# A change to a kernel

A Trainium2 kernel in raw Bass. Each change is traced through the code before it is run; then its result is given, and at the end why.

## The inputs

From the reference program:

~~~python
D_MODEL = 1024
BATCH = 1
SEQ = 512
DEPTH = 2
CHUNK = 64
LEFT_CHUNKS = 8
BAND = LEFT_CHUNKS + 1
N_HEADS = 16
HEAD_DIM = D_MODEL // N_HEADS
D_ATT = N_HEADS * HEAD_DIM
REL_CLIP = 128
N_REL = 2 * REL_CLIP + 1
D_RNN = ((4 * D_MODEL // 3 + 127) // 128) * 128
RNN_BLOCKS = 16
RNN_BLOCK_DIM = D_RNN // RNN_BLOCKS
CONV_WIDTH = 4
LRU_C = 8.0
D_FF = ((8 * D_MODEL // 3 + 127) // 128) * 128
EPS = 1e-6
IN_SPLITS = (D_RNN, 2 * D_RNN, 2 * D_RNN + D_ATT, 2 * D_RNN + 2 * D_ATT,
             2 * D_RNN + 3 * D_ATT, 2 * D_RNN + 3 * D_ATT + D_MODEL)
D_IN = 2 * D_RNN + 3 * D_ATT + 2 * D_MODEL
kernel_name = "hybrid_rglru_chunkattn_macaron"
_drawn_inputs = setup_inputs
def setup_inputs(seed: int = 0) -> dict:
    key = jax.random.key(seed)
    ks = jax.random.split(key, 32)
    nrm = lambda k, shape, scale: jax.random.normal(k, shape, jnp.float32) * scale
    gain = lambda k, shape: 1.0 + 0.02 * jax.random.normal(k, shape, jnp.float32)
    u = jax.random.uniform(ks[9], (DEPTH, D_RNN), jnp.float32, minval=0.9, maxval=0.999)
    a0 = u ** (1.0 / LRU_C)
    return {
        "x": nrm(ks[0], (BATCH, SEQ, D_MODEL), 1.0),
        "norm_ffn1": gain(ks[1], (DEPTH, D_MODEL)),
        "ffn1_w_gate": nrm(ks[2], (DEPTH, D_MODEL, D_FF), D_MODEL ** -0.5),
        "ffn1_w_up": nrm(ks[3], (DEPTH, D_MODEL, D_FF), D_MODEL ** -0.5),
        "ffn1_w_down": nrm(ks[4], (DEPTH, D_FF, D_MODEL), D_FF ** -0.5),
        "norm_mix": gain(ks[5], (DEPTH, D_MODEL)),
        "w_in": nrm(ks[6], (DEPTH, D_MODEL, D_IN), D_MODEL ** -0.5),
        "gate_bias": nrm(ks[7], (DEPTH, 2 * D_MODEL), 0.01),
        "conv_w": nrm(ks[8], (DEPTH, CONV_WIDTH, D_RNN), CONV_WIDTH ** -0.5),
        "conv_b": nrm(ks[10], (DEPTH, D_RNN), 0.01),
        "rg_w_a": nrm(ks[11], (DEPTH, RNN_BLOCKS, RNN_BLOCK_DIM, RNN_BLOCK_DIM), RNN_BLOCK_DIM ** -0.5),
        "rg_b_a": nrm(ks[12], (DEPTH, D_RNN), 0.01),
        "rg_w_x": nrm(ks[13], (DEPTH, RNN_BLOCKS, RNN_BLOCK_DIM, RNN_BLOCK_DIM), RNN_BLOCK_DIM ** -0.5),
        "rg_b_x": nrm(ks[14], (DEPTH, D_RNN), 0.01),
        "rg_lambda": jnp.log(a0) - jnp.log1p(-a0),
        "w_up_a": nrm(ks[15], (DEPTH, D_RNN, D_MODEL), D_RNN ** -0.5),
        "q_gain": gain(ks[16], (DEPTH, HEAD_DIM)),
        "k_gain": gain(ks[17], (DEPTH, HEAD_DIM)),
        "rel_table": nrm(ks[18], (DEPTH, N_HEADS, N_REL), 0.1),
        "w_up_b": nrm(ks[19], (DEPTH, D_ATT, D_MODEL), D_ATT ** -0.5),
        "w_out": nrm(ks[20], (DEPTH, D_MODEL, D_MODEL), D_MODEL ** -0.5),
        "norm_ffn2": gain(ks[21], (DEPTH, D_MODEL)),
        "ffn2_w_gate": nrm(ks[22], (DEPTH, D_MODEL, D_FF), D_MODEL ** -0.5),
        "ffn2_w_up": nrm(ks[23], (DEPTH, D_MODEL, D_FF), D_MODEL ** -0.5),
        "ffn2_w_down": nrm(ks[24], (DEPTH, D_FF, D_MODEL), D_FF ** -0.5),
    }
def setup_inputs(seed=0):
    import zlib
    import numpy as np
    out = dict(_drawn_inputs(seed))
    spreads = {}
    factors = {'norm_ffn1': 4.392,
     'norm_mix': 5.79,
     'gate_bias': 8.0,
     'rg_b_a': 23.293,
     'rg_b_x': 8.0,
     'q_gain': 8.0,
     'k_gain': 8.0,
     'rel_table': 7.362,
     'norm_ffn2': 4.984,
     'conv_b': 3.129}
    for name, (base, spread) in spreads.items():
        noise = np.random.default_rng([zlib.crc32(name.encode()), seed]).standard_normal(out[name].shape)
        drawn = base * np.exp(spread * noise) if base else spread * noise
        out[name] = __import__('jax').numpy.asarray(drawn.astype(out[name].dtype))
    for name, factor in factors.items():
        out[name] = (out[name] * factor).astype(out[name].dtype)
    return out
~~~

## The kernel

This version passes the check below. Parts that the changes do not touch are left out, as marked.

~~~python
from contextlib import ExitStack
import numpy as np
import concourse.bass as bass
from concourse import mybir
F32, F32R = mybir.dt.float32, mybir.dt.float32r
ACT, ALU = mybir.ActivationFunctionType, mybir.AluOpType
P = 128
D, S, DEPTH = 1024, 512, 2
HEADS, HD, CHUNK = 16, 64, 64
REL_CLIP, CONV, LRU_C, EPS = 128, 4, 8.0, 1e-6
RNN = ((4 * D // 3 + P - 1) // P) * P
RB = RNN // 16
FF = ((8 * D // 3 + P - 1) // P) * P
KD, KR, KF, KS = D // P, RNN // P, FF // P, S // P
PAIR = 2 * P
TURNS = FF // PAIR
SLOTS, AHEAD = 4, 3
HALF = S // 2
# ... lines 19 to 25 stand in the diff
IDLE_TURNS = (16, 4)
CW = 4 * PAIR
XR0, YR0, Q0 = 0, RNN, 2 * RNN
K0, V0, G0 = Q0 + D, Q0 + 2 * D, Q0 + 3 * D
NB = RNN // RB
REST, MAIN = P - RB, KR
GROUPS = [[0, 1], [2, 3], [4, 5, 11], [6, 7, 12, 13], [8, 14, 9, 15, 10]]
GATED = [b for group in GROUPS for b in group]
HELD = 4
ORDER = np.concatenate([np.r_[t * RB:(t + 1) * RB, MAIN * RB + t * REST:MAIN * RB + (t + 1) * REST] for t in range(KR)])
def pieces(b):
    first, last = (b - MAIN) * RB, (b - MAIN + 1) * RB
    return [(t, RB + max(first - t * REST, 0), RB + min(last - t * REST, REST), max(t * REST - first, 0))
            for t in range(first // REST, (last - 1) // REST + 1)]
def rest_of(t):
    return [b for b in range(MAIN, NB) if any(p[0] == t for p in pieces(b))]
def moved(l, b, step):
    turn = (b - MAIN) % step
    return 16 * (sum(len(pieces(n)) for n in range(MAIN + turn, b + 1, step))
                 + l * sum(len(pieces(n)) for n in range(MAIN + turn, NB, step)))
def gates_through(l, b):
    return l * 2 * NB + 2 * (GATED.index(b) + 1)
G8 = [(0, 4), (4, 8)]
G22 = [(0, 4), (4, 8), (8, 12), (12, 16), (16, 20), (20, 22)]
G11A = [(0, 4), (4, 8), (8, 11)]
# ... lines 51 to 57 stand in the diff
def ring_at(l, f):
    return l * CHUNKS + f * (FFN_CHUNKS + MIX_CHUNKS)
PAR, NPAR = {}, 0
for _name, _n in (("ffn1_next", KD), ("mix", KD), ("ffn2", KD), ("gate", 2 * KD), ("conv_w", CONV * KR),
                  ("conv_b", KR), ("b_a", NB), ("b_x", NB), ("lam", KR), ("q_gain", 1), ("k_gain", 1)):
    PAR[_name] = NPAR
    NPAR += _n
RELW = 2 * REL_CLIP + 1
RELPAD = 3 * P - 1
RELROW = 5 * P
SCRATCH = 2048
# ... lines 69 to 84 left out
    def step(self, sem, by=1):
        self.all[self.names[id(sem)]].n += by
# ... lines 87 to 89 left out
    def now(self, sem, back=0):
        self.step(sem, -back)
        v = self.all[self.names[id(sem)]].n
        self.step(sem, back)
        return v
    def next(self, sem, by=1):
        self.step(sem, by)
        return self.now(sem)
def trunk(nc, x_in, w_gate1, w_up1, w_down1, w_in, rg_band, w_up_a, w_up_b, w_out, w_gate2, w_up2, w_down2,
# ... lines 99 to 102 left out
    with ctx:
        def sb(name, shape, dt=F32):
            return ctx.enter_context(nc.sbuf_tensor(name, shape, dt))
        def views(*parts):
            made = []
            with ExitStack() as scope:
                for n, (name, shape, dt) in enumerate(parts):
                    made.append(scope.enter_context(nc.sbuf_tensor(name, shape, dt)))
            return made
# ... lines 112 to 125 left out
        h_hi, h_lo = views(("h_hi", [P, KD, S], F32R), ("h_lo", [P, KD, S], F32R))
        y_tok, = views(("y_tok", [P, KS, D], F32))
        sb("h_and_y_tok", [P, 2, KD, S])
        raw = sb("raw", [P, SLOTS, CW])
        whi, wlo = sb("whi", [P, SLOTS, CW], F32R), sb("wlo", [P, SLOTS, CW], F32R)
        tmp = sb("tmp", [P, 2, S])
        square = sb("square", [P, 2, S])
        rstd = square[:, 0, :]
        rstd_mix = sb("rstd_mix", [P, S])
        square_hi, square_lo = sb("square_hi", [P, 2, S], F32R), sb("square_lo", [P, 2, S], F32R)
        R = KR * S
        act_hi, act_lo, gate, _ = views(("act_hi", [P, KF, S], F32R), ("act_lo", [P, KF, S], F32R),
                                        ("gate", [P, 2, S], F32), ("pad_f", [P, 2048 - 8], F32))
# ... lines 139 to 147 stand in the diff
        u2, s1 = square[:, 1, :], rstd_mix[:, :]
        u, u_parts, _, rest_u = views(("u", [P, KR, S], F32), ("u_parts", [P, 2, KR, S], F32R),
                                      ("pad_r_gate", [P, R], F32), ("rest_u", [P, 2, 2, S], F32R))
        _, i_and_r = views(("pad_u", [P, 2 * R], F32), ("i_and_r", [P, 2, KR, S], F32))
        u_hi, u_lo = u_parts[:, 0, :, :], u_parts[:, 1, :, :]
        i_gate, r = i_and_r[:, 0, :, :], i_and_r[:, 1, :, :]
        block_u = [square_hi, square_lo, rest_u[:, 0, :, :], rest_u[:, 1, :, :]]
        block_gates = [tmp, square]
        _, scan, y = views(("pad_a", [P, R], F32), ("scan", [P, KR, S], F32), ("y", [P, KR, S], F32))
        ya_hi, _, ya_lo = views(("ya_hi", [P, KR, S], F32R), ("pad_b", [P, 2 * R], F32), ("ya_lo", [P, KR, S], F32R))
        TRI, N = P * (KS * (KS + 1) // 2), KD * S
        q, k, ya_out, gb_out, v, p0, p1, pt0, band2, pt1_tail = views(
# ... lines 160 to 162 left out
        o_hi, o_lo = views(("o_hi", [P, KD, S], F32R), ("o_lo", [P, KD, S], F32R))
        _, m_hi, m_lo = views(("pad_h", [P, 4 * N], F32), ("m_hi", [P, KD, S], F32R), ("m_lo", [P, KD, S], F32R))
        x_tok, _, rel_t = views(("x_tok", [P, KS, D], F32), ("pad_r", [P, 4 * N + KS * D + 3 * TRI - KS * D], F32),
# ... lines 166 to 172 left out
        hi_made, lo_made, chunk_begun = sem("hi_made"), sem("lo_made"), sem("chunk_begun")
        raw_loaded = [sem(f"raw_loaded{s}") for s in range(SLOTS)]
        for_act, for_dve = sem("for_act"), sem("for_dve")
        bank_read = [sem(f"bank_read{b}") for b in range(8)]
        silu_made = sem("silu_made")
# ... lines 178 to 197 left out
        counted = {
            "hi_made": hi_made, "lo_made": lo_made, "chunk_begun": chunk_begun, "for_act": for_act,
            "silu_made": silu_made, "for_dve": for_dve, "square_made": square_made, "square_used": square_used, "square_split": square_split, "norm_hi": norm_hi, "norm_split": norm_split,
# ... lines 201 to 214 left out
        product, sum_made, sum_lo = sem("product"), sem("sum_made"), sem("sum_lo")
        held_loaded = [sem(f"held_loaded{n}") for n in range(4)]
        gate_scaled = sem("gate_scaled")
        t_step, t_made, t_high, t_split = sem("t_step"), sem("t_made"), sem("t_high"), sem("t_split")
        counted.update({"product": product, "sum_made": sum_made, "sum_lo": sum_lo, "gate_scaled": gate_scaled,
# ... lines 220 to 232 left out
        STARTS = {"lo_made": SLOTS}
# ... lines 234 to 237 left out
        def laid(kind, *banks):
            return {(kind, t): b for t, b in enumerate(banks)}
# ... lines 240 to 247 left out
        def score_at(t, e, i):
            b = {3: 2 * e + 1, 2: 2 * e, 1: TURN_BANK[2][e] if t else 2 * e + 1, 0: 2 * e}[i]
            at = 3 * P if i == 0 and t else 0
            return b, slice(at, at + (i + 1) * P)
        block = ctx.enter_context(nc.Block())
        @block.sync
        def _(sp):
            C = counts()
            place = [0]
            lows = [SLOTS]
            low_of_slot = [0] * SLOTS
            def load(src, shape, held=P, low=None):
                s = place[0] % SLOTS
                place[0] += 1
                if low_of_slot[s]:
                    sp.wait_ge(lo_made, low_of_slot[s])
                if low is None:
                    lows[0] += 1
                    low = lows[0]
                low_of_slot[s] = low
                n = int(np.prod(shape))
                dst = raw[0:held, s, 0:n].rearrange("p (a b) -> p a b", a=shape[0])
                sp.dma_start(dst, src).then_inc(raw_loaded[s], 16)
            def rows(w, kt):
                return w.rearrange("l (k p) n -> p (l k) n", p=P)
            def pairs(w, kt, l, col, n_pairs, groups):
                v_ = rows(w, kt)
                for j in range(n_pairs):
                    for a, b in (groups[j] if isinstance(groups[0], list) else groups):
                        load(v_[:, bass.ds(l * kt + a, b - a), col + j * PAIR:col + (j + 1) * PAIR], (b - a, PAIR))
            def ffn(w_gate, w_up, w_down, l, f, behind_first=None):
                g_, u_ = rows(w_gate, KD), rows(w_up, KD)
                if behind_first:
                    for w, (a, b), parts in ((g_, G8[0], (0, 1)), (u_, G8[0], (2,)), (g_, G8[1], ()), (u_, G8[1], ())):
                        load(w[:, bass.ds(l * KD + a, b - a), 0:PAIR], (b - a, PAIR))
                        for part in parts:
                            behind_first(part)
                else:
                    for w in (g_, u_):
                        for a, b in G8:
                            load(w[:, bass.ds(l * KD + a, b - a), 0:PAIR], (b - a, PAIR))
                def held(n, dst, j, g):
                    a, b = G8[g]
                    sp.dma_start(dst.rearrange("p (a b) -> p a b", a=b - a),
                                 g_[:, bass.ds(l * KD + a, b - a), j * PAIR:(j + 1) * PAIR]
# ... lines 293 to 301 stand in the diff
                    held(2, w_a22[:, :], j + 1, 1)
# ... lines 303 to 311 stand in the diff
                sp.wait_ge(u_split, l * KR + pieces(b)[-1][0] + 1)
                if b - MAIN >= HELD:
                    sp.wait_ge(for_act, KD + gates_through(l, b - HELD))
                for t, first, last, to in pieces(b):
                    sp.dma_start(block_u[slot][to:to + last - first, :, :].bitcast(F32),
                                 u_parts[first:last, :, t, :].bitcast(F32)).then_inc(u_moved[slot], 16)
            def gates_move(l, b):
                sp.wait_ge(gate_made, gates_through(l, b))
                for t, first_row, last_row, to in pieces(b):
                    sp.dma_start(i_and_r[first_row:last_row, :, t, :],
                                 block_gates[(b - MAIN) % 2][to:to + last_row - first_row, :, :]
                                 ).then_inc(gates_moved[(b - MAIN) % 2], 16)
            def x_in_tiles(part):
                x_t = x_in.rearrange("b (t p) d -> p (b t) d", p=P)
                at = slice(X_PARTS[part][0] * P, X_PARTS[part][1] * P)
                for n in range(2):
                    toks = slice(n * KS // 2, (n + 1) * KS // 2)
                    sp.dma_start(x_tok[:, toks, at], x_t[:, toks, at]).then_inc(x_loaded[2 * part + n], 16)
            for l in range(DEPTH):
                final = l == DEPTH - 1
                if l:
                    sp.wait_ge(par_free, l)
                    sp.dma_start(par[:, :].rearrange("p (a n) -> p a n", a=1),
                                 params.rearrange("l p n -> p l n")[:, bass.ds(l, 1), :]).then_inc(par_loaded, 16)
# ... lines 336 to 338 left out
                def gate_weights(n):
                    first = 2 * RB * sum(len(group) for group in GROUPS[:n])
                    last = first + 2 * RB * len(GROUPS[n])
                    load(bands[:, bass.ds(l, 1), first:last], (1, last - first), RB)
                def half_pair(base, j, g):
                    a, b = G8[g]
                    load(win[:, bass.ds(l * KD + a, b - a), base + j * PAIR:base + (j + 1) * PAIR], (b - a, PAIR))
                def last_tile(base):
                    load(win[:, bass.ds(l * KD, KD), base + (KR - 1) * P:base + KR * P], (KD, P))
                pairs(w_in, KD, l, XR0, 3, G8)
                gate_weights(0)
                pairs(w_in, KD, l, XR0 + 3 * PAIR, 1, G8)
                gate_weights(1)
                pairs(w_in, KD, l, XR0 + 4 * PAIR, 1, G8)
# ... lines 353 to 375 left out
                pairs(w_in, KD, l, G0, KD // 2, G8)
                pairs(w_up_a, KR, l, 0, KD // 2, UP_A)
                pairs(w_in, KD, l, Q0, KD, G8)
                sp.wait_ge(band_masked, C.next(band_masked))
                sp.wait_ge(rel_stored, 32)
                def band_of(head):
                    n = head % BANDS_HELD
                    rows_ = rel_band[:, :, :].rearrange("h p n -> p h n")[:, bass.ds(l * HEADS + head, 1), :]
                    for p_, w_ in ((0, S - CHUNK), (CHUNK, S)):
                        sp.dma_start(bias_of[n][p_:p_ + CHUNK, 0:w_].rearrange("p (a n) -> p a n", a=1),
# ... lines 386 to 388 left out
                for half in range(2):
                    for a in range(0, KD, 2):
                        load(win[:, bass.ds(l * KD + a, 2), V0 + half * S:V0 + (half + 1) * S], (2, S))
                up_b = rows(w_up_b, KD)
                for t in range(KD + 1):
                    if t < KD:
                        load(win[:, bass.ds(l * KD, KD), G0 + (KD + t) * P:G0 + (KD + t + 1) * P], (KD, P))
                    else:
                        load(up_b[:, bass.ds(l * KD, 4), 0:PAIR], (4, PAIR))
                    if t >= 2:
                        sp.wait_ge(exp_made, C.next(exp_made, 2 * KS))
# ... lines 400 to 402 left out
                load(up_b[:, bass.ds(l * KD + 4, 4), 0:PAIR], (4, PAIR))
                for j in range(1, KD // 2):
                    for a, b in G8:
                        load(up_b[:, bass.ds(l * KD + a, b - a), j * PAIR:(j + 1) * PAIR], (b - a, PAIR))
                pairs(w_out, KD, l, 0, KD // 2, G8)
# ... lines 408 to 410 left out
            for c, (a, b) in enumerate(ENDS):
                for n in range(2):
                    sp.wait_ge(out_made[n], c + 1)
                    sp.dma_start(out_t[:, n * half:(n + 1) * half, a * P:b * P],
                                 y_tok[:, n * half:(n + 1) * half, a * P:b * P]).then_inc(out_stored, 16)
            sp.wait_ge(out_stored, 2 * len(ENDS) * 16)
        @block.gpsimd
        def _(pool):
            C = counts()
            nc.gpsimd.memset(soft[:, 0, :], 0.0).then_inc(lo_made, SLOTS)
            nc.gpsimd.memset(soft[:, 1, :], 0.0).then_inc(square_used, 2)
            nc.gpsimd.memset(ident[:, :], 0.0).then_inc(consts_made, 1)
            nc.gpsimd.memset(ones[:, :].bitcast(F32), 1.0).then_inc(chunk_begun, AHEAD)
            nc.gpsimd.memset(ones_head[:, :].bitcast(F32), 0.0).then_inc(consts_made, 1)
            pool.wait_ge(consts_made, 2)
            nc.gpsimd.affine_select(out=ident[:, :], in_=ident[:, :], compare_op=ALU.not_equal, fill=1.0, base=0,
# ... lines 427 to 432 left out
            def lo(src):
                s = ring[0] % SLOTS
                ring[0] += 1
                pool.wait_ge(hi_made, ring[0])
                nc.gpsimd.tensor_tensor(wlo[:, s, :], src, whi[:, s, :].bitcast(F32), ALU.subtract
                                        ).then_inc(lo_made, 1)
            def plain(n):
                for _ in range(n):
                    lo(raw[:, place[0] % SLOTS, :])
                    place[0] += 1
            def ffn():
# ... lines 444 to 455 stand in the diff
                plain(MIX_CHUNKS)
                ffn()
        @block.scalar
        def _(act):
            C = counts()
            place, at = [0], [0]
            def ring(n=1):
                for _ in range(n):
                    s = place[0] % SLOTS
                    place[0] += 1
                    act.wait_ge(raw_loaded[s], C.next(raw_loaded[s], 16))
                    rounded(raw[:, s, :])
# ... lines 468 to 472 left out
            def rounded_held(n, src):
                act.wait_ge(held_loaded[n], C.next(held_loaded[n], 16))
                rounded(src)
            def rounded_sum(base, n, src):
                act.wait_ge(sum_made, base + n)
                rounded(src)
# ... lines 479 to 507 left out
            def ffn(gains, ends=False, first=None, behind=None, ahead=2):
                sum_high()
                ring(ahead - 1)
                for j in (T3, T2, T1, T4):
                    act.wait_ge(t_made, C.next(t_made))
                    nc.scalar.activation(t_hi[:, j, :, :], tf[:, j, :, :], ACT.Copy).then_inc(t_high, C.made(t_high))
                rstd_from(4)
                if first:
                    first()
                for m in range(2):
                    C.step(bank_read[m])
                    act.wait_ge(bank_read[m], C.now(bank_read[m]))
                    nc.scalar.activation(gates4[:, m, :], gates4[:, m, :], ACT.Silu
                                         ).then_inc(silu_made, C.made(silu_made))
# ... lines 522 to 531 stand in the diff
                    for _ in range(n):
                        hi_of(act_hi[:, turned_to[0], :], act_raw[:, turned_to[0], :])
                        turned_to[0] += 1
# ... lines 535 to 540 stand in the diff
                                         ).then_inc(bank_read[GATE_BANKS[0]], C.made(bank_read[GATE_BANKS[0]]))
                    C.step(product, PARTS - 1)
                    for b in GATE_BANKS[1:]:
# ... lines 544 to 579 stand in the diff
                    ring(len(G22) - (AHEAD if ends and j == KD // 2 - 1 else 0))
                    for t in (2 * j, 2 * j + 1):
                        if ends:
                            C.step(bank_read[4 + t % 4])
                        else:
                            renewed(t, 4 + t % 4, gains(t))
            act.preload_act_table_set("natural_log_exp_and_others")
            act.dma_start(next_gain[:, :], first_gain).then_inc(gain_loaded, 16)
            act.dma_start(par[:, :].rearrange("p (a n) -> p a n", a=1),
                          params.rearrange("l p n -> p l n")[:, 0:1, :]).then_inc(par_loaded, 16)
            act.dma_start(rel_t[:, RELPAD:RELPAD + RELW], rel_rev).then_inc(rel_loaded, 16)
# ... lines 591 to 620 left out
            def bands_made():
                act.wait_ge(rel_stored, 16)
                act.dma_start(rel_band[:, :, :], bass.AP(rel_rows, P - 1, [[RELROW, DEPTH * HEADS], [-1, P], [1, S]])
                              ).then_inc(rel_stored, 16)
            for l in range(DEPTH):
# ... lines 626 to 666 left out
                def decayed(first, last):
                    for m in range(first, last):
# ... lines 669 to 813 left out
                for t in range(KD):
                    for g, parts in enumerate(zip(*pt)):
                        for e, part in enumerate(parts):
# ... lines 817 to 845 left out
            for c, (a, b) in enumerate(ENDS):
# ... lines 847 to 850 left out
        def _(dve):
# ... lines 852 to 885 left out
            def lo_sum(c, src):
                dve.wait_ge(hi_made, c + 1)
                nc.vector.tensor_tensor(wlo[:, c % SLOTS, :], src, whi[:, c % SLOTS, :].bitcast(F32), ALU.subtract
                                        ).then_inc(sum_lo, C.made(sum_lo))
            def tees(gain):
# ... lines 891 to 894 left out
                b11, b12 = hx[:, 0:KD // 2, 0:HALF], hx[:, 0:KD // 2, HALF:S]
                b21, b22 = hx[:, KD // 2:KD, 0:HALF], hx[:, KD // 2:KD, HALF:S]
# ... lines 897 to 905 left out
            def t_low(j, made):
                dve.wait_ge(t_high, C.now(t_high) + made)
                nc.vector.tensor_tensor(t_lo[:, j, :, :], tf[:, j, :, :], t_hi[:, j, :, :].bitcast(F32), ALU.subtract
                                        ).then_inc(t_split, C.made(t_split))
            def ffn(l, f, gain, ends=False, behind=None):
                def halved(part):
                    return part.rearrange("p (m n) -> p m n", m=2)
                def sums_held(unit):
                    for n in (1, 2, 0):
                        dve.wait_ge(held_loaded[n], C.next(held_loaded[n], 16))
                    nc.vector.tensor_tensor(w_s1[:, :], w_a21[:, :], w_a22[:, :], ALU.add
                                            ).then_inc(sum_made, C.made(sum_made))
                    dve.wait_ge(sum_made, C.now(sum_made))
                    nc.vector.tensor_tensor(w_s2[:, :], w_s1[:, :], w_a11[:, :], ALU.subtract
                                            ).then_inc(sum_made, C.made(sum_made))
# ... lines 921 to 933 stand in the diff
                    for t in range(first, last):
                        lo_of(act_lo[:, t, :], act_raw[:, t, :], act_hi[:, t, :])
                base = ring_at(l, f) + 4
                for m in range(2):
                    dve.wait_ge(for_dve, C.next(for_dve))
# ... lines 939 to 956 stand in the diff
                                            ).then_inc(sum_made, C.made(sum_made))
                    lo_sum(base + RING_S3, w_a21[:, :])
                    p1, p6, p2, p5, p7, p3, p4 = GATE_BANKS
                    def added(dst, b, other):
                        return nc.vector.tensor_tensor(halved(dst) if dst is u2 or dst is u4 else dst,
                                                       halved(ps[:, b, :]), halved(other), ALU.add)
                    def scaled(tiles, toks):
                        nc.vector.tensor_tensor(gates4[:, tiles, toks], gates4[:, tiles, toks],
                                                square[:, 0:1, toks].to_broadcast([P, 2, HALF]), ALU.mult
                                                ).then_inc(gate_scaled, C.made(gate_scaled))
# ... lines 967 to 972 stand in the diff
                    lo_sum(base + RING_S4, w_s2[:, :])
                    dve.wait_ge(product, C.next(product))
                    added(gates4[:, first, left], p2, s1).then_inc(bank_read[p2], C.made(bank_read[p2]))
                    dve.wait_ge(bank_read[p2], C.now(bank_read[p2]))
                    scaled(first, left)
                    if (l, f, unit) == (0, 0, 0):
                        dve.wait_ge(rel_stored, 16)
                    dve.wait_ge(product, C.next(product))
                    added(u4, p5, u2).then_inc(bank_read[p5], C.made(bank_read[p5]))
                    dve.wait_ge(product, C.next(product))
                    dve.wait_ge(bank_read[p5], C.now(bank_read[p5]))
                    added(gates4[:, second, right], p7, u4)
                    added(u2, p7, u2).then_inc(bank_read[p7], C.made(bank_read[p7]))
                    dve.wait_ge(bank_read[p7], C.now(bank_read[p7]))
                    scaled(second, right)
                    dve.wait_ge(product, C.next(product))
# ... lines 989 to 1017 stand in the diff
                    dve.wait_ge(for_dve, C.next(for_dve))
                    nc.vector.scalar_tensor_tensor(x[:, t, :], ps[:, 4 + t % 4, :], 0.5, x[:, t, :], ALU.mult, ALU.add
                                                   ).then_inc(bank_read[4 + t % 4], C.made(bank_read[4 + t % 4]))
                    if ends:
                        for c in {KD - 3: (0, 1), KD - 1: (2, 3)}.get(t, ()):
                            a, b = ENDS[c]
                            dve.wait_ge(end_turned[1], c + 1)
                            nc.vector.tensor_copy(y_tok[:, KS // 2:KS, a * P:b * P], end_block(1, c)
                                                  ).then_inc(out_made[1], 1)
                    else:
# ... lines 1028 to 1035 left out
            def squares_added(first, last):
                for t in range(first, last):
# ... lines 1038 to 1056 left out
            for l in range(DEPTH):
# ... lines 1058 to 1244 left out
                def inverted(blocks):
                    at = slice(min(blocks), max(blocks) + 1)
# ... lines 1247 to 1319 left out
        def _(pe):
# ... lines 1321 to 1323 left out
            def chunk():
                s = place[0] % SLOTS
                place[0] += 1
                pe.wait_ge(lo_made, C.next(lo_made))
                begun[0] = False
                return s
            def sum_chunk(made):
                s = place[0] % SLOTS
                place[0] += 1
                pe.wait_ge(sum_lo, made)
# ... lines 1334 to 1349 left out
            def pair(groups, kt, banks, hi, lo, ready, wait, behind=None):
                for g, (a, z) in enumerate(groups):
                    s = chunk()
                    for m, b in enumerate(banks):
                        if g == 0:
                            bank_free(b)
                        for kk in range(a, z):
                            if wait and m == 0:
                                pe.wait_ge(split_lo, C.next(split_lo))
                            ins = tile_product(b, *columns(s, (kk - a) * PAIR, m), hi[:, kk, :], lo[:, kk, :],
# ... lines 1360 to 1401 left out
            def opened(banks, a, z, wait):
                s = chunk()
                for m, b in enumerate(banks):
                    if a == 0:
                        pe.wait_ge(bank_read[b], C.now(bank_read[b]))
                    for kk in range(a, z):
                        if wait and m == 0:
                            pe.wait_ge(split_lo, C.next(split_lo))
                        ins = tile_product(b, *columns(s, (kk - a) * PAIR, m), h_hi[:, kk, :], h_lo[:, kk, :],
# ... lines 1411 to 1416 left out
            def strassen():
                low, high = slice(0, KD // 2), slice(KD // 2, KD)
                left, right = slice(0, HALF), slice(HALF, S)
                def seventh(s, b, x_hi, x_lo):
                    pe.wait_ge(bank_read[b], C.now(bank_read[b]))
                    for m in range(2):
                        to = ps[:, b, m * HALF:(m + 1) * HALF]
                        for kk in range(KD // 2):
                            w_hi, w_lo = columns(s, kk * PAIR, m)
                            ins = pe.matmul(to, w_hi, x_lo[:, kk, :], start=m == kk == 0, stop=False)
                            if not begun[0]:
                                ins.then_inc(chunk_begun, C.made(chunk_begun))
                                begun[0] = True
                            pe.matmul(to, w_hi, x_hi[:, kk, :], start=False, stop=False)
                            ins = pe.matmul(to, w_lo, x_hi[:, kk, :], start=False,
                                            stop=m == 1 and kk == KD // 2 - 1)
                    ins.then_inc(product, C.made(product))
                    C.step(bank_read[b])
                def of_h(k, toks):
                    return h_hi[:, k, toks], h_lo[:, k, toks]
                def of_t(j, split):
                    pe.wait_ge(t_split, C.now(t_split) + split)
                    return t_hi[:, j, :, :], t_lo[:, j, :, :]
                sums = C.now(sum_lo)
                p1, p6, p2, p5, p7, p3, p4 = GATE_BANKS
                seventh(chunk(), p1, *of_h(low, left))
                seventh(sum_chunk(sums + 1), p6, *of_t(T2, 1))
                seventh(chunk(), p2, *of_h(high, left))
                seventh(sum_chunk(sums + 2), p5, *of_t(T1, 2))
                seventh(sum_chunk(sums + 3), p7, *of_t(T3, 3))
                seventh(sum_chunk(sums + 4), p3, *of_h(high, right))
                seventh(chunk(), p4, *of_t(T4, 4))
                C.step(sum_lo, 4)
            def ffn(ends=False, begins=False):
                C.step(rstd_made)
                if begins:
                    opened((0, 1), *G8[0], True)
                    x_turned(2)
                    opened((2, 3), *G8[0], False)
                    opened((0, 1), *G8[1], True)
                    opened((2, 3), *G8[1], False)
                else:
                    pair(G8, KD, (0, 1), h_hi, h_lo, for_dve, True)
# ... lines 1460 to 1468 stand in the diff
                         ending if ends and j == KD // 2 - 1 else None)
            def turning(times, n):
                for _ in range(times):
                    pe.transpose(ps[:, 0, n * P:(n + 1) * P], ident[:, :], ident[:, :])
            pe.wait_ge(consts_made, 5)
            turning(IDLE_TURNS[0], 0)
            def x_turned(part):
                for n in range(KS):
                    if n % 2 == 0:
                        pe.wait_ge(x_loaded[2 * part + n // 2], 16)
                    for t in range(*X_PARTS[part]):
# ... lines 1480 to 1490 left out
            for l in range(DEPTH):
# ... lines 1492 to 1496 left out
                def columns_turned(g):
                    if g == 0:
                        pe.wait_ge(rstd_made, C.next(rstd_made))
                        pe.wait_ge(bank_read[1], C.now(bank_read[1]))
                        for n in range(KS):
                            at = slice(n * P, (n + 1) * P)
# ... lines 1503 to 1505 left out
                def xr(t, **how):
                    pair(G8, KD, (BANK["xr", t], BANK["xr", t + 1]), h_hi, h_lo, for_dve, t == 0, **how)
                def yr(t, **how):
                    pair(G8, KD, (BANK["yr", t], BANK["yr", t + 1]), h_hi, h_lo, for_dve, False, **how)
                def gates(group):
                    s = chunk()
                    for n, b in enumerate(group):
# ... lines 1513 to 1547 left out
                for t in range(0, KD, 2):
                    pair(G8, KD, (BANK["g", t], BANK["g", t + 1]), h_hi, h_lo, for_dve, False)
# ... lines 1550 to 1561 left out
                for t in range(0, 2 * KD, 2):
                    pair(G8, KD, (BANK["qk", t], BANK["qk", t + 1]), h_hi, h_lo, for_dve, False)
                    if t:
                        head_sums(t - 2)
                def scores(t, blocks):
                    for i in blocks:
# ... lines 1568 to 1571 left out
                        for e in range(2):
                            b, part = score_at(t, e, i)
                            head = slice(e * HD, (e + 1) * HD)
# ... lines 1575 to 1579 left out
                for half in range(2):
                    for a in range(0, KD, 2):
                        s = chunk()
                        for t in range(KS):
# ... lines 1584 to 1586 left out
                            for kk in (a, a + 1):
                                at = (kk - a) * S
                                tok = slice(t * P, (t + 1) * P)
# ... lines 1590 to 1628 left out
                def weighted(t):
                    for b in (*TURN_BANK[0], *TURN_BANK[1], OUT_BANK):
                        pe.wait_ge(bank_read[b], C.now(bank_read[b]))
                    for g, (_, _, keys) in enumerate(TURNED):
# ... lines 1633 to 1654 left out
                for m in range(2):
                    b = mix_bank(UB_T + m)
                    pe.wait_ge(bank_read[b], C.now(bank_read[b]))
                    for kk in range(*G8[0]):
                        tile_product(b, *columns(s, kk * PAIR, m), o_hi[:, kk, :], o_lo[:, kk, :], kk == 0, False)
                s = chunk()
                pe.wait_ge(bank_read[OUT_BANK], C.now(bank_read[OUT_BANK]))
                for m in range(2):
                    b = mix_bank(UB_T + m)
                    for kk in range(*G8[1]):
                        ins = tile_product(b, *columns(s, (kk - G8[1][0]) * PAIR, m), o_hi[:, kk, :], o_lo[:, kk, :],
# ... lines 1666 to 1668 left out
                for t in range(2, KD, 2):
                    pair(G8, KD, (mix_bank(UB_T + t), mix_bank(UB_T + t + 1)), o_hi, o_lo, for_dve, False)
                for t in range(0, KD, 2):
                    pair(G8, KD, (mix_bank(OUT_T + t), mix_bank(OUT_T + t + 1)), m_hi, m_lo, for_dve, t == 0)
# ... lines 1673 to 1710 left out
~~~

## The check

Each version is built for the chip and then run in the instruction-level simulator with its race detector on. The run must end, and the outputs must be finite and agree with the reference within bounds. A version can fail by a data race, a semaphore race, a deadlock, NaN or inf, wrong values, a read of memory that it has not written, or a refusal by the build. The simulator fills memory that was never written with NaN and refuses most reads of bytes that still belong to an earlier tile.

## Change 1, to the kernel above

~~~diff
--- before.py
+++ after.py
@@ -19,7 +19,8 @@
 FIRST = 2
 UNITS = (KF - FIRST) // 4
 PARTS = 7
-RING_A11, RING_S2, RING_A12, RING_S1, RING_S3, RING_S4, RING_A22 = range(PARTS)
+UPS = 4
+RING_A11, RING_S2, RING_A12, RING_S1, RING_S3, RING_S4, RING_A22 = range(UPS, UPS + PARTS)
 T1, T2, T3, T4 = range(4)
 GATE_BANKS = (0, 1, 2, 6, 0, 1, 2)
 UP_BANKS = ((4, 5), (3, 7))
@@ -51,7 +52,7 @@
 G11B = [(0, 3), (3, 6), (6, 9), (9, 11)]
 UP_A = [G11A, G11A, G11B, G11B]
 XR_CHUNKS = (KR // 2) * len(G8) + 1
-UNIT_CHUNKS = PARTS + 4
+UNIT_CHUNKS = UPS + PARTS
 FFN_CHUNKS = 4 + UNITS * UNIT_CHUNKS + (KD // 2) * len(G22)
 MIX_CHUNKS = 2 * XR_CHUNKS + len(GROUPS) + sum(map(len, UP_A)) + 2 * KD + 2 * KD + KD + KD + KD
 CHUNKS = 2 * FFN_CHUNKS + MIX_CHUNKS
@@ -139,9 +140,8 @@
         _, act_raw, gates4, u4 = views(("pad_act_hi", [P, KF, S], F32), ("act_raw", [P, KF, S], F32),
                                        ("gates4", [P, 4, S], F32), ("u4", [P, S], F32))
         u4 = u4[:, :]
-        w_a22, t_hi, t_lo, w_s1, w_s2 = views(("w_a22", [P, CW], F32), ("t_hi", [P, 4, 4, HALF], F32R),
-                                              ("t_lo", [P, 4, 4, HALF], F32R), ("w_s1", [P, CW], F32),
-                                              ("w_s2", [P, CW], F32))
+        w_a22, w_s1, w_s2, t_hi, t_lo = views(("w_a22", [P, CW], F32), ("w_s1", [P, CW], F32), ("w_s2", [P, CW], F32),
+                                              ("t_hi", [P, 4, 4, HALF], F32R), ("t_lo", [P, 4, 4, HALF], F32R))
         _, hx, tf, w_a11, w_a21 = views(("pad_hx", [P, KF + FIRST, S], F32), ("hx", [P, KD, S], F32),
                                         ("tf", [P, 4, 4, HALF], F32), ("w_a11", [P, CW], F32), ("w_a21", [P, CW], F32))
         w_a12 = tmp[:, :, :].rearrange("p a n -> p (a n)")
@@ -293,9 +293,12 @@
                                  ).then_inc(held_loaded[n], 16)
                 for unit in range(UNITS):
                     j = 1 + 2 * unit
+                    for n in (j, j + 1):
+                        for a, b in G8:
+                            load(u_[:, bass.ds(l * KD + a, b - a), n * PAIR:(n + 1) * PAIR], (b - a, PAIR))
                     if unit:
                         sp.wait_ge(sum_lo, ((2 * l + f) * UNITS + unit) * 4)
-                        sp.wait_ge(lo_made, lows[0] - 4)
+                        sp.wait_ge(lo_made, lows[0] - UPS)
                     else:
                         sp.wait_ge(chunk_begun, AHEAD + ring_at(l, f) + (2 if behind_first else 1))
                     held(1, w_a21[:, :], j + 1, 0)
@@ -303,9 +306,6 @@
                     held(0, w_a11[:, :], j, 0)
                     held(3, w_a12, j, 1)
                     lows[0] += 3
-                    for n in (j, j + 1):
-                        for a, b in G8:
-                            load(u_[:, bass.ds(l * KD + a, b - a), n * PAIR:(n + 1) * PAIR], (b - a, PAIR))
                 pairs(w_down, KF, l, 0, KD // 2, G22)
             def u_moves(l, b):
                 slot = (b - MAIN) % HELD
@@ -444,12 +444,12 @@
                 plain(4)
                 for unit in range(UNITS):
                     base = ring[0]
+                    plain(UPS)
                     lo(w_a11[:, :])
                     ring[0] = base + RING_A12
                     lo(w_a12)
                     ring[0] = base + RING_A22
                     lo(w_a22[:, :])
-                    plain(4)
                 plain((KD // 2) * len(G22))
             for l in range(DEPTH):
                 ffn()
@@ -522,10 +522,9 @@
                 for m in range(2):
                     C.step(bank_read[2 + m])
                 sums = C.now(sum_made)
-                rounded_held(0, w_a11[:, :])
-                rounded_sum(sums, 2, w_s2[:, :])
-                rounded_held(3, w_a12)
+                ring(AHEAD)
                 def silu(tiles, toks):
+                    act.wait_ge(gate_scaled, C.next(gate_scaled))
                     nc.scalar.activation(gates4[:, tiles, toks], gates4[:, tiles, toks], ACT.Silu
                                          ).then_inc(silu_made, C.made(silu_made))
                 def act_high(n):
@@ -535,6 +534,13 @@
                 turned_to = [0]
                 for unit in range(UNITS):
                     last = unit == UNITS - 1
+                    ring()
+                    for banks in UP_BANKS:
+                        for b in banks:
+                            C.step(bank_read[b])
+                    rounded_held(0, w_a11[:, :])
+                    rounded_sum(sums, 2, w_s2[:, :])
+                    rounded_held(3, w_a12)
                     rounded_sum(sums, 1, w_s1[:, :])
                     act.wait_ge(product, C.next(product))
                     nc.scalar.activation(s1, ps[:, GATE_BANKS[0], :], ACT.Copy
@@ -544,36 +550,26 @@
                         C.step(bank_read[b])
                     rounded_sum(sums, 3, w_a21[:, :])
                     rounded_sum(sums, 4, w_s2[:, :])
-                    act.wait_ge(gate_scaled, C.next(gate_scaled))
                     silu(slice(0, 2), slice(0, HALF))
                     rounded_held(2, w_a22[:, :])
                     ring()
-                    act.wait_ge(gate_scaled, C.next(gate_scaled))
                     silu(slice(2, 4), slice(HALF, S))
                     ring()
-                    act.wait_ge(gate_scaled, C.next(gate_scaled))
-                    silu(slice(0, 2), slice(HALF, S))
-                    ring()
-                    act.wait_ge(gate_scaled, C.next(gate_scaled))
-                    silu(slice(2, 4), slice(0, HALF))
-                    ring()
+                    if last:
+                        ring()
+                        act_high(2)
+                        silu(slice(0, 2), slice(HALF, S))
+                        act_high(2)
+                        silu(slice(2, 4), slice(0, HALF))
+                    else:
+                        silu(slice(0, 2), slice(HALF, S))
+                        ring()
+                        silu(slice(2, 4), slice(0, HALF))
                     C.step(sum_made, 4)
                     sums = C.now(sum_made)
-                    for banks in UP_BANKS:
-                        for b in banks:
-                            C.step(bank_read[b])
-                    if not last:
-                        rounded_held(0, w_a11[:, :])
-                        rounded_sum(sums, 2, w_s2[:, :])
-                        rounded_held(3, w_a12)
+                act_high(2)
                 act.wait_ge(product, C.now(product))
-                act_high(6)
-                ring()
-                act_high(6)
-                ring()
-                act_high(8)
-                ring()
-                act_high(2)
+                act_high(KF - 6)
                 if behind:
                     behind()
                 for j in range(KD // 2):
@@ -921,13 +917,14 @@
                 def third_sum():
                     nc.vector.tensor_tensor(w_a21[:, :], w_a11[:, :], w_a21[:, :], ALU.subtract
                                             ).then_inc(sum_made, C.made(sum_made))
-                def up_scaled(m, t, b):
+                def up_scaled(t, b):
                     dve.wait_ge(for_dve, C.next(for_dve))
                     nc.vector.tensor_tensor(act_raw[:, t, :], ps[:, b, :], rstd, ALU.mult
                                             ).then_inc(bank_read[b], C.made(bank_read[b]))
-                def up_gated(m, t, b, silus):
+                def up_gated(t, m, silus):
                     dve.wait_ge(silu_made, silus)
-                    dve.wait_ge(bank_read[b], C.now(bank_read[b]))
+                    for b in (2, 3, *UP_BANKS[0], *UP_BANKS[1]):
+                        dve.wait_ge(bank_read[b], C.now(bank_read[b]))
                     nc.vector.tensor_tensor(act_raw[:, t, :], act_raw[:, t, :], gates4[:, m, :], ALU.mult
                                             ).then_inc(to_split, C.made(to_split))
                 def act_low(first, last):
@@ -939,18 +936,25 @@
                     nc.vector.tensor_tensor(gates4[:, m, :], ps[:, m, :], rstd, ALU.mult
                                             ).then_inc(bank_read[m], C.made(bank_read[m]))
                 t_low(T1, 3)
-                sums_held(0)
                 t_low(T3, 1)
-                third_sum()
-                lo_sum(base + RING_S2, w_s2[:, :])
                 t_low(T4, 4)
                 C.step(t_high, 4)
                 for m in range(2):
-                    up_scaled(m, m, 2 + m)
+                    up_scaled(m, 2 + m)
                 for m in range(2):
-                    up_gated(m, m, 2 + m, C.next(silu_made))
+                    up_gated(m, m, C.next(silu_made))
+                sums_held(0)
+                third_sum()
                 for unit in range(UNITS):
                     last = unit == UNITS - 1
+                    t = FIRST + UPS * unit
+                    if not last:
+                        for m in range(2):
+                            up_scaled(t + m, UP_BANKS[0][m])
+                    lo_sum(base + RING_S2, w_s2[:, :])
+                    if not last:
+                        for m in range(2):
+                            up_scaled(t + 2 + m, UP_BANKS[1][m])
                     lo_sum(base + RING_S1, w_s1[:, :])
                     dve.wait_ge(held_loaded[3], C.next(held_loaded[3], 16))
                     nc.vector.tensor_tensor(w_s2[:, :], w_a12, w_s2[:, :], ALU.subtract
@@ -967,6 +971,11 @@
                     left, right = slice(0, HALF), slice(HALF, S)
                     first, second = slice(0, 2), slice(2, 4)
                     C.step(product)
+                    if last:
+                        dve.wait_ge(product, C.now(product))
+                        dve.wait_ge(sum_lo, C.now(sum_lo))
+                        for m in range(4):
+                            up_scaled(t + m, UP_BANKS[m // 2][m % 2])
                     dve.wait_ge(product, C.next(product))
                     dve.wait_ge(bank_read[p1], C.next(bank_read[p1]))
                     added(u2, p6, s1).then_inc(bank_read[p6], C.made(bank_read[p6]))
@@ -989,29 +998,21 @@
                     added(gates4[:, first, right], p3, u4).then_inc(bank_read[p3], C.made(bank_read[p3]))
                     dve.wait_ge(bank_read[p3], C.now(bank_read[p3]))
                     scaled(first, right)
+                    if last:
+                        act_low(0, 2)
                     dve.wait_ge(product, C.next(product))
                     added(gates4[:, second, left], p4, u2).then_inc(bank_read[p4], C.made(bank_read[p4]))
                     dve.wait_ge(bank_read[p4], C.now(bank_read[p4]))
                     scaled(second, left)
+                    if last:
+                        act_low(2, 4)
+                    for m in range(4):
+                        up_gated(t + m, m, C.next(silu_made, 4) - 1 if m == 0 else C.now(silu_made))
                     base += UNIT_CHUNKS
-                    silus = C.next(silu_made, 4)
-                    if last:
-                        act_low(0, 9)
-                    else:
+                    if not last:
                         sums_held(unit + 1)
                         third_sum()
-                    for n, banks in enumerate(UP_BANKS):
-                        t = FIRST + 4 * unit + 2 * n
-                        for m in range(2):
-                            up_scaled(2 * n + m, t + m, banks[m])
-                        for m in range(2):
-                            up_gated(2 * n + m, t + m, banks[m], silus - 1 + n)
-                        if n == 0:
-                            if last:
-                                act_low(9, 18)
-                            else:
-                                lo_sum(base + RING_S2, w_s2[:, :])
-                act_low(18, KF)
+                act_low(4, KF)
                 if behind:
                     behind()
                 for t in range(KD):
@@ -1460,9 +1461,9 @@
                     pair(G8, KD, (2, 3), h_hi, h_lo, for_dve, False,
                          lambda g: g == 0 and summed(4))
                 for unit in range(UNITS):
-                    strassen()
                     for banks in UP_BANKS:
                         pair(G8, KD, banks, h_hi, h_lo, for_dve, False)
+                    strassen()
                 C.step(t_split, 4)
                 for j in range(KD // 2):
                     pair(G22, KF, (4 + 2 * (j % 2), 5 + 2 * (j % 2)), act_hi, act_lo, for_dve, j == 0,
~~~

### Trace

1. The hunks in order.
 - Constants: `UPS = 4`, and the `RING_*` places become 4..10.
 - `UNIT_CHUNKS` stays 11.
 - Views: the order becomes `w_a22, w_s1, w_s2, t_hi, t_lo`, in the bytes of `act_hi`.
 - Sync: the four up loads of a unit move ahead of its held loads; `lows[0] - UPS` replaces `lows[0] - 4`.
 - Pool: `plain(UPS)` moves to the front of the unit.
 - Scalar: three up chunks are rounded ahead, the held parts move into the loop, the `gate_scaled` wait moves into `silu`, and `act_high` becomes 2, 2, 2, KF-6.
 - Vector helpers: `up_gated` now waits on six banks.
 - Vector loop: `up_scaled` runs before `lo_sum(base + RING_S1, ...)`, or after product 1 in the last unit; `act_low` becomes (0,2), (2,4), (4,KF).
 - Tensor: the up pairs precede `strassen()`.

2. Ring order. KF = 22, UNITS = 5. The tensor queue takes up0..3, then A11, S2, A12, S1, S3, S4, A22, at places 4..10. Scalar for unit 0 does `ring(AHEAD)` (up0..2), `ring()` (up3), held 0, sum 2, held 3, sum 1, sum 3, sum 4, held 2: the same order. A non-last unit then rings three times, giving the next unit's up0..2. The last unit also rings three times, for down0..2, the same lead as the three removed rings. Pool: `plain(UPS)` leaves `ring[0]` at base+4 for A11; 6 and 10 follow, ending at base+11. Vector uses `base + RING_S2` = base+5, and so on, with `base += UNIT_CHUNKS`. All four agree modulo SLOTS.

3. Sync counts. Does `lows[0] - UPS` name the previous unit's A22? `lo_made` order per unit is four ups, A11, A12, A22. After the four loads `lows[0]` is four past the previous A22, so the subtraction gives exactly that one. `lows[0] += 3` follows. The `sum_lo` wait of `unit * 4` (plus earlier units) covers S4 of the previous unit. Together they cover the pool, scalar and vector reads of `w_a11`, `w_a12`, `w_a21` and `w_a22` before the DMAs rewrite them. The up loads need only `lo_made` of the chunk four loads back.

4. New layout, in fp32 elements from the region start: `w_a22` 0–1024, `w_s1` 1024–2048, `w_s2` 2048–3072, `t_hi` 3072–7168, `t_lo` 7168–11264. The sum is 11264 = KF*S, so `act_raw` at 11264 is not touched.
 - At the first ffn `x_tok` lies at 0–4096. `w_s1` is written only after `held_loaded[2]`. That load waits `AHEAD + ring_at + 2`, and chunk 1 begins behind `x_turned(2)`, so the transposes have read.
 - At ffn2, `o_hi` and `o_lo` (0–8192) were read before w_out; `t_made` follows the x it produced.

5. Early `act_high`. Tiles 0,1 land on `w_a22`, 2,3 on `w_s1`, 4,5 on `w_s2`. Is each dead? The third `ring()` in the last unit is down2, chunk A22+1+2. The exact wait in `rounded` is left out. With `chunk_begun` preset to AHEAD and four slots, reusing the slot needs the chunk three earlier begun, which is A22. The tensor queue begins A22 only after its `lo_made` (pool has read `w_a22`) and after `sum_chunk(sums + 4)` (vector has read `w_s1` and `w_s2`). Scalar's own reads precede. Tile 5 ends at 3072, exactly where `t_hi` starts, so products still reading T4 are unharmed. Tiles 6..21 come after `act.wait_ge(product, C.now(product))`, the seventh product. 2+2+2+16 = 22.

6. `act_raw` overlaps. `hx` is at 12288 (tiles 2–9), `tf` at 16384 (10–17), `w_a11` at 20480 (18,19), `w_a21` at 21504 (20,21).
 - Unit 0 writes tiles 2–5 before Strassen rather than after. The up product reached `for_dve` only after all of `h_hi` and `h_lo` existed, and T1..T4 are made from `hx` before `t_high`, on which `t_low(T4, 4)` waits.
 - Unit 2 writes 10–13, over `tf` bytes whose last readers were scalar's `t_hi` copies and the three or four `t_low`s, long past.
 - Unit 4 writes 18–21 over live weights. Its `up_scaled` comes after `wait_ge(product, C.now(product))`: product 1 implies pool's `lo(w_a11)` through `lo_made`. It also comes after `wait_ge(sum_lo, C.now(sum_lo))`, which includes S3, the last use of `w_a21`; scalar's rounding precedes through `hi_made`. Closed.

7. Vector read-after-write. The Trainium skill's Vector page says that the DRAIN does not make a same-engine read-after-write safe. `up_gated` reads what `up_scaled` wrote, and the new loop waits bank_read on 2, 3, 4, 5, 3 and 7 banks' current counts, so each write has completed. For tiles 0,1 the waits on 4, 5, 7 name older counts. Could one be ahead of the hardware? `summed(4)` and `rstd_from(4)` release bank 4 before the products can be scaled by `rstd`. The line where vector counts that release is left out; printed vector ffn lines add no later step, and nothing printed puts an unmet count there.

8. Silu counts. Silus run first-left, second-right, first-right, second-left, the order of `scaled`. For m = 0 the wait is 3 of 4, enough for tile 0's two halves; m = 1..3 wait for 4. The next unit's `added(gates4...)` comes after these waits, so the silu is not overtaken; nor is the gating, since `sums_held(unit + 1)` waits before it for a `sum_made` of an add that vector issues after the gating.

9. Deadlock, middle unit. Up pair (4,5) needs the banks freed by the previous unit's `up_scaled`, issued early; (3,7) likewise. In unit 0 bank 3 is freed by `up_scaled(1, 3)`, before `sums_held(0)`. Scalar's S1 needs A11 begun, which needs bank 0 from the previous p7 add. Vector's `lo_sum(S1)` follows only two up results, already ahead of A11 on the tensor queue. S3 on scalar needs product 1 and S2 begun; S2 needs `lo_sum(S2)`, which is before S1's. No loop.

10. Deadlock, last unit. Vector defers `up_scaled` until product 1; Strassen uses banks 0, 1, 2, 6 only, so it needs none of 4, 5, 3, 7. `act_low(0, 2)` waits for scalar's first `act_high(2)`, which needs A22 begun: that needs bank 2 (p2 add done), `t_split` 4 and `lo_made`, none behind `act_low`. `act_low(2, 4)` needs the second `act_high(2)`, behind the third silu, whose `gate_scaled` was issued before `act_low(0, 2)`. The fourth silu's `scaled` precedes `act_low(2, 4)`. The order closes, and 2+2+18 = 22 lows.

11. Other counters. `for_dve` consumption follows the new tensor order: ups of a unit before its products, which use `product`. `sum_lo` order stays S2, S1, S3, S4. The `rel_stored` wait for unit 0 still precedes the writes to `u4` and `gates4` tiles 2,3, where `rel_t` (24320–24960) lies; the moved up writes end at 22528.

12. Weighing. No fault was found on any of the places. The riskiest new access is the last unit's `up_scaled` over `w_a11`/`w_a21`, closed by the `product` and `sum_lo` waits; next is `act_high(2)` over `w_a22`, closed by the `chunk_begun` chain. The remaining doubt is in the unprinted body of `rounded` and the unprinted bank counts of vector. The forecast is a pass.

Verdict before the run: it passes the check (chance of passing: 83 in 100).

### Result

The version passed the check. It also gave the right result on a Trainium2 chip.

## Why change 1 passed

A near version read memory that it had not written, or went out of bounds:

~~~text
RuntimeError: Attempt to read data for sbuf tensor w_a11 (id: 50) accessed memory that's potentially conflicting with
  - act_raw (line 111, 
~~~

From that version to this one:

~~~diff
--- before.py
+++ after.py
@@ -949,9 +949,11 @@
                     last = unit == UNITS - 1
                     t = FIRST + UPS * unit
-                    for m in range(2):
-                        up_scaled(t + m, UP_BANKS[0][m])
+                    if not last:
+                        for m in range(2):
+                            up_scaled(t + m, UP_BANKS[0][m])
                     lo_sum(base + RING_S2, w_s2[:, :])
-                    for m in range(2):
-                        up_scaled(t + 2 + m, UP_BANKS[1][m])
+                    if not last:
+                        for m in range(2):
+                            up_scaled(t + 2 + m, UP_BANKS[1][m])
                     lo_sum(base + RING_S1, w_s1[:, :])
                     dve.wait_ge(held_loaded[3], C.next(held_loaded[3], 16))
@@ -970,4 +972,9 @@
                     first, second = slice(0, 2), slice(2, 4)
                     C.step(product)
+                    if last:
+                        dve.wait_ge(product, C.now(product))
+                        dve.wait_ge(sum_lo, C.now(sum_lo))
+                        for m in range(4):
+                            up_scaled(t + m, UP_BANKS[m // 2][m % 2])
                     dve.wait_ge(product, C.next(product))
                     dve.wait_ge(bank_read[p1], C.next(bank_read[p1]))
~~~

The tightest place is the last unit. `t = FIRST + UPS * unit` gives 18, so `up_scaled` writes `act_raw` tiles 18 to 21. By the printed views, `act_raw` starts at element 11264 per partition, `w_a11` at 20480 and `w_a21` at 21504. Tiles 18 and 19 are therefore the bytes of `w_a11`, and tiles 20 and 21 those of `w_a21`.

The near version scaled tiles 18 and 19 before `lo_sum(base + RING_S2, ...)`, with nothing ordering the write behind every read of `w_a11`. Its message names `w_a11` and `act_raw`. The reader is likely scalar's `rounded_held(0, w_a11[:, :])` or pool's `lo(w_a11[:, :])`.

The passing version skips those calls under `if not last` and issues them after two waits. `dve.wait_ge(product, C.now(product))` means that the first product is complete. That product took its chunk behind `lo_made`, so pool's read of `w_a11`, itself behind `hi_made`, is over. `dve.wait_ge(sum_lo, C.now(sum_lo))` covers `lo_sum(base + RING_S3, w_a21[:, :])`, which is the last read of `w_a21` and itself waits for scalar's rounding. Deferral makes no cycle: the products use banks 0, 1, 2 and 6, and the up results sit in 4, 5, 3 and 7.

The rule comes from the code's overlapping views and the message: bytes may be overwritten only after their last reader.

The trace in hindsight. The forecast was right. Step 6 decided it, with the tile map and the two waits, and step 10 showed that the deferral cannot deadlock. Three small slips. Step 9 says that vector's `lo_sum(S1)` "follows only two up results": in a middle unit it stands behind all four `up_scaled` calls, two before `lo_sum(base + RING_S2, ...)` and two after it. All four results are ahead of A11 on the tensor queue, so the conclusion holds. Step 11 places `rel_t` under "`gates4` tiles 2,3": tile 2 is 23552 to 24064 and tile 3 is 24064 to 24576, so of the `gates4` tiles `rel_t` from 24320 meets only tile 3; it meets `u4` as well. Step 1 says "waits on six banks": the tuple gives six waits on five banks, since 3 stands twice. Steps 5 and 7 rested on left-out lines, the body of `rounded` and vector's count for bank 4. The simulator pass shows no race or hang there in this run, and the chip run gave the right result.

To carry over. When a write into a reused view is moved ahead of other work, map each trip's tiles to bytes and check the last trip separately: a buffer still live there needs a wait that covers its last reader on every engine.
